# A change to a kernel

A Trainium2 kernel in raw Bass. Each change is traced through the code before it is run; then its result is given, and at the end why.

## The inputs

From the reference program:

~~~python
D_MODEL = 1024
BATCH = 1
SEQ = 1024
DEPTH = 2
N_A_LAYERS = DEPTH // 2
N_B_LAYERS = DEPTH - N_A_LAYERS
POOL_WINDOWS = (2, 4, 8, 16)
N_POOL_GROUPS = len(POOL_WINDOWS)
POOL_GROUP = D_MODEL // N_POOL_GROUPS
HEAD_DIM = 64
N_HEADS = D_MODEL // HEAD_DIM
N_KV_HEADS = 4
GQA_GROUP = N_HEADS // N_KV_HEADS
WINDOW = 128
BLOCK = 128
ROPE_THETA = 10000.0
D_FF = ((8 * D_MODEL + 3 * 256 - 1) // (3 * 256)) * 256
PLE_DIM = 256
RMS_EPS = 1e-6
NEG_INF = -1e30
kernel_name = "yoco_pool_swa_sink_hybrid"
_drawn_inputs = setup_inputs
def setup_inputs(seed: int = 0) -> dict:
    key = jax.random.key(seed)
    ks = jax.random.split(key, 20)
    f32 = jnp.float32
    def nrm(k, shape, fan_in):
        return jax.random.normal(k, shape, f32) * (fan_in ** -0.5)
    def gain(k, shape):
        return 1.0 + 0.05 * jax.random.normal(k, shape, f32)
    return {
        "x": jax.random.normal(ks[0], (BATCH, SEQ, D_MODEL), f32),
        "p": jax.random.normal(ks[1], (DEPTH, BATCH, SEQ, PLE_DIM), f32),
        "mix_pre_g": gain(ks[2], (DEPTH, D_MODEL)),
        "mix_post_g": gain(ks[3], (DEPTH, D_MODEL)),
        "ffn_pre_g": gain(ks[4], (DEPTH, D_MODEL)),
        "ffn_post_g": gain(ks[5], (DEPTH, D_MODEL)),
        "pool_w": nrm(ks[6], (N_A_LAYERS, N_POOL_GROUPS, POOL_GROUP, POOL_GROUP), POOL_GROUP),
        "pool_scale": 1.0 + 0.1 * jax.random.normal(ks[7], (N_A_LAYERS, D_MODEL), f32),
        "kv_norm_g": gain(ks[8], (D_MODEL,)),
        "w_k": nrm(ks[9], (D_MODEL, N_KV_HEADS * HEAD_DIM), D_MODEL),
        "w_v": nrm(ks[10], (D_MODEL, N_KV_HEADS * HEAD_DIM), D_MODEL),
        "w_q": nrm(ks[11], (N_B_LAYERS, D_MODEL, N_HEADS * HEAD_DIM), D_MODEL),
        "w_o": nrm(ks[12], (N_B_LAYERS, N_HEADS * HEAD_DIM, D_MODEL), N_HEADS * HEAD_DIM),
        "sinks": 0.5 * jax.random.normal(ks[13], (N_B_LAYERS, N_HEADS), f32),
        "w_ff_gate": nrm(ks[14], (DEPTH, D_MODEL, D_FF), D_MODEL),
        "w_ff_up": nrm(ks[15], (DEPTH, D_MODEL, D_FF), D_MODEL),
        "w_ff_down": nrm(ks[16], (DEPTH, D_FF, D_MODEL), D_FF),
        "ple_norm_g": gain(ks[17], (DEPTH, D_MODEL)),
        "w_ple_gate": nrm(ks[18], (DEPTH, D_MODEL, D_MODEL), D_MODEL),
        "w_ple_proj": nrm(ks[19], (DEPTH, PLE_DIM, D_MODEL), PLE_DIM),
    }
def setup_inputs(seed=0):
    import zlib
    import numpy as np
    out = dict(_drawn_inputs(seed))
    spreads = {}
    factors = {'sinks': 8.0, 'ple_norm_g': 6.444}
    for name, (base, spread) in spreads.items():
        noise = np.random.default_rng([zlib.crc32(name.encode()), seed]).standard_normal(out[name].shape)
        drawn = base * np.exp(spread * noise) if base else spread * noise
        out[name] = __import__('jax').numpy.asarray(drawn.astype(out[name].dtype))
    for name, factor in factors.items():
        out[name] = (out[name] * factor).astype(out[name].dtype)
    return out
~~~

## The kernel

This version passes the check below. Parts that the changes do not touch are left out, as marked.

~~~python
from contextlib import ExitStack
import numpy as np
import concourse.bass as bass
from concourse import mybir
P = 128
F32 = mybir.dt.float32
F32R = mybir.dt.float32r
BF16 = mybir.dt.bfloat16
ALU = mybir.AluOpType
ACT = mybir.ActivationFunctionType
AX = mybir.AxisListType
D = 1024
SEQ = 1024
TILES = SEQ // P
PAIRS = TILES // 2
KD = D // P
HALF = 512
HEAD = 64
HEADS = D // HEAD
KV_HEADS = 4
GQA = HEADS // KV_HEADS
# ... lines 22 to 25 left out
GROUPS = D_FF // GROUP
PLE = 256
EPS = 1e-6
NEG = -2.0 ** 103
# ... lines 30 to 33 left out
def constants():
    s, t = np.arange(P)[:, None], np.arange(P)[None, :]
    first, inner, before = [], [], []
    for w in WINDOWS:
        near = (t >= s) & (t - s < w)
        first.append(near / np.minimum(t + 1, w).astype(np.float32) - (s == t))
        inner.append(near / np.float32(w) - (s == t))
        before.append(((t + P - s < w) / np.float32(w))[:, :LONGEST])
    inv = (1.0 / (10000.0 ** (np.arange(0, HEAD, 2, dtype=np.float32) / np.float32(HEAD)))).astype(np.float32)
# ... lines 43 to 58 stand in the diff
    return i + 2
def free(i):
    return i + 1
def trunk(nc, I, out):
    ctx = ExitStack()
    with ctx:
        credited = []
        def sem(name):
            return ctx.enter_context(nc.semaphore(name))
        def sem_c(name):
            s = sem(name)
# ... lines 70 to 72 left out
        class Phase:
            def __init__(self, *events, count=PAIRS):
                self.base = {}
                for e in events:
                    if e not in families:
                        families[e], rounds[e] = [sem_c(f"{e}{p}") for p in range(2)], 0
                    self.base[e] = rounds[e]
# ... lines 80 to 82 left out
            def done(self, e, i):
                return done(self.base[e] + i)
            def free(self, e, i):
                return free(self.base[e] + i)
# ... lines 87 to 96 left out
        ident = sb("ident", [P, P])
        small = sb("small", [P, 64])
# ... lines 99 to 113 left out
        Z = region("Z", 186 * KIB,
# ... lines 115 to 155 left out
                   at(100, ("kT", [P, TILES + 1, KV_HEADS, P], F32), ("V", [P, TILES + 1, GROUP], F32),
                      ("mask", [P, 2, 2 * P], F32),
# ... lines 158 to 160 left out
                   at(164, *[(f"probs{g}", [P, D], F32) for g in range(KV_HEADS)]),
                   at(180, ("post_gain", [P, D], F32)), at(92, ("ple_sig", [P, 2, HALF], F32)),
                   at(180, ("k_rot", [P, KV_HEADS, 2, HEAD], F32), ("rope_a", [P, 256], F32), ("rope_b", [P, 256], F32)),
                   at(180, ("pt1", [P, KD, P], F32)), at(180, ("q_raw", [P, 2, HALF], F32)),
                   at(24, ("turned_cos", [P, SEQ], F32), ("turned_sin", [P, SEQ], F32)))
        A = B = DD = E = Z
        raw = [Z[f"raw{i}"] for i in range(SLOTS)]
        pool_raw, pool_xn = [Z["pool_raw0"], Z["pool_raw1"]], [Z["pool_xn0"], Z["pool_xn1"]]
        xn, tmp = [Z["xn0"], Z["xn1"]], Z["tmp"]
        xt_hi, xt_lo = [DD["xt0_hi"], DD["xt1_hi"]], [DD["xt0_lo"], DD["xt1_lo"]]
        post_gain = E["post_gain"]
        kT, V = B["kT"], B["V"]
        qo = B["qo"]
# ... lines 174 to 180 stand in the diff
        sums = Z["sums"]
        sink_exp = Z["sink_exp"]
        sinks_placed = Z["sinks_placed"]
        recip = Z["recip"]
        placed = Z["sums_placed"]
        ps = ctx.enter_context(nc.psum_tensor("ps", [P, 8, HALF], F32))
        def banks(b, n=2):
            return ps[:, b:b + n, :].rearrange("p b c -> p (b c)")
# ... lines 189 to 195 left out
        for name, count in (("ple0", 10), ("kv", 4), ("mask", 1), ("q", 8), ("o", 8), ("ple1", 10)):
            BASE[name] = n
            n += count
        raw_loaded = [sem(f"raw_loaded{i}") for i in range(SLOTS)]
        pool_raw_loaded = [sem(f"pool_raw_loaded{j}") for j in range(2)]
        pool_w_hi, pool_w_ready = sem("pool_weight_hi_done"), sem("pool_weights_ready")
        hi_done = sem("weight_hi_done")
        w_ready = sem("weights_ready")
        def loaded(base, j, g=0):
            return raw_loaded[(base + j) % SLOTS], 16 * ((base + j) // SLOTS + 1 + g)
# ... lines 206 to 210 left out
        def load_unit(sp, base, j, src, g=0):
            if not isinstance(g, int) or base + j + 6 * g >= SLOTS:
                sp.wait_ge(w_ready, base + j + 6 * g - SLOTS + 1)
            slot = raw[(base + j) % SLOTS]
            sp.dma_start(shape_of(src, slot), src).then_inc(loaded(base, j)[0], 16)
        def cut_hi(act, base, j, dst, g=0, columns=slice(0, D)):
            s, value = loaded(base, j, g)
            act.wait_ge(s, value)
            act.activation(dst, shape_of(dst, raw[(base + j) % SLOTS][:, columns]), ACT.Copy).then_inc(hi_done, 1)
        def cut_lo(dve, base, j, dst_hi, dst_lo, g=0):
            dve.wait_ge(hi_done, base + j + 6 * g + 1)
            dve.tensor_tensor(dst_lo, shape_of(dst_lo, raw[(base + j) % SLOTS]), dst_hi.bitcast(F32),
                              ALU.subtract).then_inc(w_ready, 1)
        def cut_hi_scaled(act, base, j, dst, columns):
# ... lines 225 to 227 left out
            for n, scale in enumerate(columns):
                last = act.activation(dst[:, n, :], raw[(base + j) % SLOTS][:, n * width:(n + 1) * width], ACT.Copy,
                                      scale=scale)
            last.then_inc(hi_done, 1)
        def cut_lo_scaled(dve, base, j, dst_hi, dst_lo, columns):
            dve.wait_ge(hi_done, base + j + 1)
# ... lines 234 to 243 left out
        consts_loaded = sem("consts_loaded")
        first_consts_loaded = sem("first_consts_loaded")
        pool_consts_loaded = sem("pool_consts_loaded")
        w_pool_scaled = sem("w_pool_scaled")
        x_loaded = [sem(f"x_loaded{t}") for t in range(TILES)]
        gain_loaded = sem("gain_loaded")
        post_gain_loaded = sem("post_gain_loaded")
        consts_set = sem("consts_set")
# ... lines 252 to 255 left out
        S = {}
# ... lines 257 to 267 left out
        pool_gain_loaded = sem("pool_gain_loaded")
        p_loaded = [sem(f"p_loaded{p}") for p in range(2)]
        stored = sem("stored")
        def tile(i, p):
            return bass.ds((2 * i + p) * D, D)
        def square_sum(act, s, i, p, ready=None):
# ... lines 274 to 276 left out
            act.activation(xn[p][:, :], H[:, tile(i, p)], ACT.Square, scale=D ** -0.5, accum_out=ssum[p]).then_inc(s["ssum"][p], 1)
        def inv_rms(pool, s, i, p, sums_, mean_, rstd_, names=("ssum", "mean", "rstd")):
            pool.wait_ge(s[names[0]][p], s.done(names[0], i))
            pool.tensor_tensor(mean_, sums_, eps, ALU.add).then_inc(s[names[1]][p], 1)
            pool.wait_ge(s[names[1]][p], s.done(names[1], i))
            pool.tensor_tensor(rstd_, mean_, minus_half, ALU.pow).then_inc(s[names[2]][p], 1)
        def normed(dve, s, i, p, row=gain, xn=xn):
            dve.wait_ge(s["rstd"][p], s.done("rstd", i))
            dve.scalar_tensor_tensor(out=xn[p][:, :], in0=H[:, tile(i, p)], scalar=rstd[p], in1=row[:, :],
                                     op0=ALU.mult, op1=ALU.mult).then_inc(s["xn"][p], 1)
        def t_banks_read(pe, s, i, p):
            pe.wait_ge(s["lo"][1 - p], s.done("lo", i) if p else s.free("lo", i))
        def scaled(dve, s, i, p):
            dve.wait_ge(s["rstd"][p], s.done("rstd", i))
            dve.tensor_scalar(xn[p][:, :], H[:, tile(i, p)], rstd[p], None, ALU.mult).then_inc(s["xn"][p], 1)
# ... lines 292 to 297 left out
        def turned_hi(act, s, i, p, dst):
# ... lines 299 to 301 left out
            act.activation(dst, banks(0).rearrange("p (k c) -> p k c", k=KD), ACT.Copy).then_inc(s["hi"][p], 1)
# ... lines 303 to 310 left out
        def staggered(eng, parts, before=(), after=(), head=True, tail=True, unrolled=False):
# ... lines 312 to 351 left out
        def add_post(dve, s, i, p):
            src = banks(2 + 2 * p)
            dve.wait_ge(s["rstd2"][p], s.done("rstd2", i))
            dve.scalar_tensor_tensor(out=src, in0=src, scalar=rstd2[p], in1=post_gain[:, :],
                                     op0=ALU.mult, op1=ALU.mult).then_inc(s["scaled"][p], 1)
            dve.wait_ge(s["scaled"][p], s.done("scaled", i))
            dve.tensor_tensor(H[:, tile(i, p)], H[:, tile(i, p)], src, ALU.add).then_inc(s["added"][p], 1)
# ... lines 359 to 370 left out
        def fn_rms(pool, L, i, p):
            n = TILES * L + 2 * i + p
            pool.wait_ge(FN["ssum"], done(n))
            pool.tensor_tensor(mean_f, ssum_f, eps, ALU.add).then_inc(FN["mean"], 1)
            pool.wait_ge(FN["mean"], done(n))
            pool.tensor_tensor(rstd_f, mean_f, minus_half, ALU.pow).then_inc(FN["rstd"], 1)
        def fn_normed(dve, L, i, p):
# ... lines 378 to 380 left out
            dve.scalar_tensor_tensor(out=tmp[:, :], in0=H[:, tile(i, p)], scalar=rstd_f, in1=gain[:, :],
                                     op0=ALU.mult, op1=ALU.mult).then_inc(FN["xn"], 1)
# ... lines 383 to 397 left out
        def fn_raw(act, L, i, p):
            n = 2 * i + p
            act.wait_ge(FN["turned"], done(TILES * L + n))
            if n < 4:
                act.activation(piece(t_raw[1], n), ps[:, 6, :], ACT.Copy)
                act.activation(piece(t_raw[4], n), ps[:, 7, :], ACT.Copy).then_inc(FN["raw"], 1)
            else:
                act.activation(piece(t_raw[3], n - 4), ps[:, 6, :], ACT.Copy)
                act.activation(piece(xb["b22"][0], n - 4), ps[:, 7, :], ACT.Copy).then_inc(FN["hi"], 1)
        def fn_hi(act, L, i, p):
            n = 2 * i + p
            if n < 4:
                act.wait_ge(FN["raw"], 1 + 4 * L + n + 1)
                act.activation(piece(xb["b11"][0], n), piece(t_raw[1], n), ACT.Copy)
                act.activation(piece(xb["b21"][0], n), piece(t_raw[4], n), ACT.Copy).then_inc(FN["hi"], 1)
# ... lines 413 to 452 left out
        def row_load(eng, dst, src, s):
            eng.dma_start(dst[:, :], src.partition_broadcast(P)).then_inc(s, 16)
        gain_columns = {name: [gain[:, 8 * n + k:8 * n + k + 1] for k in range(KD)] for n, name in enumerate(("kv", "q"))}
        def column_load(eng, name, src):
            n = ("kv", "q").index(name)
            eng.dma_start(gain[:, 8 * n:8 * n + 8], src.rearrange("(k p) -> p k", p=P), allow_slow_non_contiguous=True).then_inc(gain_loaded, 16)
# ... lines 459 to 487 left out
        def pool_normed(act, i, p):
# ... lines 489 to 494 left out
            act.activation(pool_xn[p][:, :], H[:, tile(i, p)], ACT.Copy, scale=rstd[p]).then_inc(s["xn"][p], 1)
        W = {n: (Z[f"{n.lower()}_hi"], Z[f"{n.lower()}_lo"]) for n in ORDER}
        X = {"A11": xb["b11"], "S3": xb["t3"], "S2": xb["t2"], "A12": xb["b21"], "S1": xb["t1"], "A22": xb["t4"],
# ... lines 498 to 514 left out
        F = {
            "product": sem_c("ffn_product_ready"), "copied": sem_c("ffn_bank_copied"),
            "form_loaded": {n: sem(f"ffn_loaded_{n.lower()}") for n in W_RAW},
            "form_sum": {e: sem_c(f"ffn_form_summed_{e}") for e in ("vector", "pool")},
            "form_hi": sem_c("ffn_form_hi_done"), "form": {e: sem_c(f"ffn_form_ready_{e}") for e in ("vector", "pool")},
            "wd_loaded": [sem(f"ffn_loaded_down{t}") for t in range(2)], "wd_sum": sem("ffn_down_form_summed"),
            "wd_hi": sem("ffn_down_hi_done"), "wd": sem("ffn_down_weights_ready"),
            "t_hi": sem("ffn_x_form_hi_done"), "t": sem("ffn_x_form_ready"),
            "silu": sem_c("ffn_silu_done"),
            "up0": sem_c("ffn_up0_done"), "up1": sem_c("ffn_up1_done"), "act": sem_c("ffn_act_done"),
            "late_sum": sem("ffn_last_form_summed"), "late_form": sem("ffn_last_form_ready"),
            "d_sum": sem("ffn_act_form_summed"), "d_hi": sem("ffn_act_form_hi_done"), "d_form": sem("ffn_act_form_ready"),
            "down": sem("ffn_down_product_ready"), "d_copied": sem("ffn_down_bank_copied"), "summed": sem("ffn_down_summed"),
            "spilled": sem("ffn_spilled"), "back": [sem(f"ffn_back_loaded{j}") for j in range(TILES)],
            "ssum2": sem("ffn_out_ssum"), "mean2": sem("ffn_out_mean"), "rstd2": sem("ffn_out_rstd"),
            "scaled": sem("ffn_out_scaled"),
# ... lines 531 to 703 left out
        def d_copy_first(act, L, g, h, j):
# ... lines 705 to 708 left out
            act.activation(ps[:, (5, 7)[j], :], ps[:, (4, 3)[j], :], ACT.Copy).then_inc(F["d_copied"], 1)
        def d_copy_u(act, L, g, h, j):
# ... lines 711 to 713 left out
            act.activation(ps[:, (6, 3)[j], :], ps[:, (5, 7)[j], :], ACT.Copy).then_inc(F["d_copied"], 1)
        def quarters(x):
            return x.rearrange("p (q c) -> p q c", q=2)
        def d_his(act, L, g, h, batches=range(4)):
# ... lines 718 to 720 left out
            for b in batches:
                act.wait_ge(made[0], made[1] + (2, 2, 3, 4)[b])
                if b == 0:
                    act.activation(ac[0][:, :, :], ac[1][:, :, :], ACT.Copy).then_inc(F["d_hi"], 1)
                if b == 1:
                    a1 = ab[1][:, 0:2, :] if h == 0 else act_late[:, :, 0:QUARTER]
                    act.activation(ab[0][:, 0:2, :], a1, ACT.Copy).then_inc(F["d_hi"], 1)
                if b == 2 and h == 0:
                    act.activation(ab[0][:, 2:4, :], ab[1][:, 2:4, :], ACT.Copy).then_inc(F["d_hi"], 1)
                if b == 2 and h == 1:
                    act.activation(ab[0][:, 2, :], ab[1][:, 2, :], ACT.Copy)
                    act.activation(ab[0][:, 3, :], act_late[:, 1, QUARTER:], ACT.Copy).then_inc(F["d_hi"], 1)
                if b == 3:
                    act.activation(s4[0][:, :], s4[1][:, :], ACT.Copy).then_inc(F["d_hi"], 1)
# ... lines 735 to 765 left out
        def copy_u(act, L, g, t):
            act.wait_ge(F["product"], nth("S2", L, g, t))
            act.wait_ge(F["up0"], 1 + tau(L, g, t))
            act.activation(ps[:, 2, :], ps[:, 1, :], ACT.Copy).then_inc(F["copied"], 1)
# ... lines 770 to 840 left out
        def form_sum(eng, name, L, g, t):
            other, op = {"S3": ("A21", ALU.subtract), "S1": ("A21", ALU.add), "S2": ("S3", ALU.subtract),
                         "S4": ("S2", ALU.subtract)}[name]
            eng.wait_ge(F["form_loaded"][name], 16 * (tau(L, g, t) + 1))
            if name == "S4":
                eng.wait_ge(*ready("S2", L, g, t))
            if other == "A21":
                eng.wait_ge(F["form_loaded"]["A21"], 16 * (tau(L, g, t) + 1))
            else:
                eng.wait_ge(*summed("S1" if name == "S2" else other, L, g, t))
# ... lines 851 to 888 left out
        def form_lo(eng, name, L, g, t):
            eng.wait_ge(F["form_hi"], nth_hi(name, L, g, t))
            if name == "S3":
                eng.wait_ge(*summed("S2", L, g, t))
            eng.tensor_tensor(W[name][1][:, :, :], form_raw(name), W[name][0][:, :, :].bitcast(F32),
                              ALU.subtract).then_inc(ready(name, L, g, t)[0], 1)
        def up_second_half(dve, L, g, t):
# ... lines 896 to 901 left out
            dve.tensor_tensor(act_late[:, t, :], ps[:, 1, :], m7[:, :], ALU.add).then_inc(F["up1"], 1)
        def up_first_half(dve, L, g, t):
# ... lines 904 to 906 left out
            dve.tensor_tensor(up0[:, :], ps[:, 2, :], m7[:, :], ALU.add).then_inc(F["up0"], 1)
        def times_up(dve, L, g, t, h):
# ... lines 909 to 911 left out
            if h == 0:
                a, up0 = ab_raw[:, t:t + 3:2, :], up0_last if is_last(g, t) else m7
                dve.tensor_tensor(a, quarters(up0[:, :]), a, ALU.mult).then_inc(F["act"], 1)
            else:
                a = act_late[:, t, :]
                dve.tensor_tensor(a, m7[:, :], a, ALU.mult).then_inc(F["act"], 1)
        def d_sums(eng, L, g, h, forms=range(4)):
# ... lines 919 to 926 left out
            for k in forms:
                if k == 0:
                    eng.wait_ge(F["act"], 1 + 2 * tau(L, g, 1) + h + 1)
                    if not late:
                        eng.wait_ge(F["down"], PRODUCTS * (u + 1))
                    eng.tensor_tensor(s3, a11, a21, ALU.subtract).then_inc(made, 1)
                if k == 1:
                    eng.tensor_tensor(s1, a21, a22, ALU.add).then_inc(made, 1)
                if k == 2:
                    eng.wait_ge(made, count + 2)
                    eng.tensor_tensor(s2, a22, s3, ALU.subtract).then_inc(made, 1)
                if k == 3:
                    eng.wait_ge(made, count + 3)
                    eng.tensor_tensor(s4[:, :], a12, s2, ALU.subtract).then_inc(made, 1)
        def d_los(eng, L, g, h):
# ... lines 942 to 945 left out
            eng.wait_ge(made, count + 4)
            eng.wait_ge(F["d_hi"], 4 * u + 1)
            eng.tensor_tensor(ac[1][:, :, :], ac[2][:, :, :], ac[0][:, :, :].bitcast(F32), ALU.subtract).then_inc(form, 1)
            eng.wait_ge(F["d_hi"], 4 * u + 2)
            a1 = ab[2][:, 0:2, :] if h == 0 else act_late[:, :, 0:QUARTER]
            eng.tensor_tensor(ab[1][:, 0:2, :], a1, ab[0][:, 0:2, :].bitcast(F32), ALU.subtract).then_inc(form, 1)
            eng.wait_ge(F["d_hi"], 4 * u + 3)
# ... lines 953 to 959 left out
            eng.wait_ge(F["d_hi"], 4 * u + 4)
            eng.tensor_tensor(s4[1][:, :], s4[2][:, :], s4[0][:, :].bitcast(F32), ALU.subtract).then_inc(form, 1)
        def d_adds(dve, L, g, h, first_group=False, between=None):
            u, bank_of, begun = half_of(L, g, h), {x[:2]: x[2] for x in DOWN}, set()
            for k, (name, j, q, c) in enumerate(ADDS):
# ... lines 965 to 970 left out
                else:
                    dve.tensor_tensor(dst, dst, src, ALU.add).then_inc(F["summed"], 1)
                if between:
                    between(k)
        def ffn_dve_first(dve, L):
# ... lines 976 to 991 left out
            t_lo(3, slice(3, 4), 3, last + 1).then_inc(F["t"], 1)
# ... lines 993 to 996 left out
            t_lo(2, slice(0, 4), 4, last + 4).then_inc(F["t"], 1)
            if L == 0:
                form_lo(dve, "S1", L, g, t)
            t_lo(1, slice(0, 4), 5, last + 4).then_inc(F["t"], 1)
            form_lo(dve, "A22", L, g, t)
            t_lo(4, slice(0, 4), 6, last + 4).then_inc(F["t"], 1)
# ... lines 1003 to 1069 left out
        def ffn_post_rms(pool, L, j):
# ... lines 1071 to 1074 left out
            pool.tensor_tensor(mean2[0], ssum2[0], eps, ALU.add).then_inc(f["mean2"], 1)
# ... lines 1076 to 1079 left out
        def ffn_post(dve, L, j):
# ... lines 1081 to 1084 left out
            dve.scalar_tensor_tensor(out=Hj, in0=Hj, scalar=rstd2[0], in1=post_gain[:, :],
                                     op0=ALU.mult, op1=ALU.mult).then_inc(f["scaled"], 1)
            dve.wait_ge(f["back"][j], 16 * (L + 1))
            dve.wait_ge(f["scaled"], n0 + j + 1)
            dve.tensor_tensor(Hj, Hj, Z[f"back{j}"][:, :], ALU.add).then_inc(post_added[L], 1)
# ... lines 1090 to 1141 left out
        def ple_dve(dve, L, i, p):
            g, s, t = G, S[f"ple{L}"], TILES * L + 2 * i + p
            dve.wait_ge(ple_added[L], 1 + 2 * (2 * i + p))
            for c in range(2):
# ... lines 1146 to 1150 left out
                dve.tensor_tensor(tmp[:, c * HALF:(c + 1) * HALF], ps[:, 6 + c, :], ple_sig[:, c, :],
                                  ALU.mult).then_inc(g["prod"][c], 1)
            for c in range(2):
                dve.wait_ge(g["prod"][c], done(t))
                dst = H[:, bass.ds((2 * i + p) * D + c * HALF, HALF)]
                dve.tensor_tensor(dst, dst, tmp[:, c * HALF:(c + 1) * HALF], ALU.add).then_inc(ple_added[L], 1)
# ... lines 1157 to 1161 left out
        def p_hi(act, L, i, p):
# ... lines 1163 to 1165 left out
            act.activation(pT[p][0][:, :, :], p_raw[p][:, :, :], ACT.Copy).then_inc(s["p_hi"][p], 1)
# ... lines 1167 to 1175 left out
        v_copied = sem("v_copied")
        rope_step = sem("rope_step")
        kv_zeroed = sem("kv_zeroed")
# ... lines 1179 to 1203 left out
        def kv_act(act, i, p):
            act.wait_ge(s_kv["k_turned"][p], s_kv.done("k_turned", i))
            act.activation(kT[:, bass.ds(2 * i + p + 1, 1), :, :].rearrange("p a b c -> p (a b c)"),
                           ps[:, 6 + p, :], ACT.Copy).then_inc(k_copied[p], 1)
        def rope(dve, base, src1, src2, c, s, dst1, dst2, ta, tb, bank_read, n=1):
            dve.tensor_tensor(ta, src1, c, ALU.mult).then_inc(rope_step, 1)
            dve.tensor_tensor(tb, src2, s, ALU.mult).then_inc(rope_step, 1)
            dve.wait_ge(rope_step, base + 2)
            dve.tensor_tensor(dst1[0], dst1[1](ta), dst1[1](tb), ALU.subtract).then_inc(rope_step, 1)
            dve.wait_ge(rope_step, base + 3)
            dve.tensor_tensor(ta, src2, c, ALU.mult).then_inc(rope_step, 1)
            dve.tensor_tensor(tb, src1, s, ALU.mult).then_inc(rope_step, 1)
            dve.wait_ge(rope_step, base + 5)
            dve.tensor_tensor(dst2[0], dst2[1](ta), dst2[1](tb), ALU.add).then_inc(bank_read, 1)
# ... lines 1218 to 1236 left out
        q_product, q_copied, q_rot = sem_c("q_product_ready"), sem_c("q_copied"), sem_c("q_rotated")
        Q_STEPS = [(2 * g + s, h) for g in range(KV_HEADS) for h in range(2) for s in range(2)]
        LAST_Q = len(Q_STEPS) - 1
# ... lines 1240 to 1243 left out
        def q_pe(pe, n):
# ... lines 1245 to 1253 left out
            if n >= 4:
                pe.wait_ge(q_rot, done(n - 4))
# ... lines 1256 to 1259 left out
        def q_copy(act, n):
# ... lines 1261 to 1265 left out
            act.activation(q_raw[:, n % 2, :], q_bank(n), ACT.Copy).then_inc(q_copied, 1)
        def q_swap(sp, n):
            sp.wait_ge(q_copied, done(n))
            if n >= 2:
                sp.wait_ge(q_rot, done(n - 2))
# ... lines 1271 to 1273 left out
        def q_times_cos(dve, n):
# ... lines 1275 to 1278 left out
            dve.tensor_tensor(q_bank(n), q_bank(n), turned_cos[:, h * HALF:(h + 1) * HALF], ALU.mult).then_inc(rope_step, 1)
        def q_rotated(dve, n):
            b, h = Q_STEPS[n]
            dve.wait_ge(q_swapped[n % 2], 16 + 64 * (n // 2 + 1))
            dve.tensor_tensor(q_other(n), q_other(n), turned_sin[:, h * HALF:(h + 1) * HALF], ALU.mult).then_inc(rope_step, 1)
            dve.wait_ge(rope_step, 5 * TILES + 2 * n + 2)
            dve.tensor_tensor(qo[:, 4 * h:4 * h + 4, b * P:(b + 1) * P], q_bank(n).rearrange("p (t c) -> p t c", c=P),
                              q_other(n).rearrange("p (t c) -> p t c", c=P), ALU.add).then_inc(q_rot, 1)
# ... lines 1287 to 1301 left out
        STEPS_A = TILES * KV_HEADS
        probs = [DD[f"probs{g}"] for g in range(KV_HEADS)]
        pt = [tmp[:, :].rearrange("p (k c) -> p k c", k=KD), E["pt1"]]
        mask = B["mask"]
        neg_sinks_set = sem("neg_sinks_set")
        at_scores, at_neg_max, at_gap = [sem(f"att_{x}") for x in ("scores", "neg_max", "sink_gap")]
        at_probs, at_sum, at_recip, at_normed = [sem(f"att_{x}") for x in ("probs", "sum", "recip", "normed")]
        at_turned, at_pv, at_out = [sem(f"att_{x}") for x in ("p_turned", "pv", "out")]
        at_pt_even, at_pt_odd = [sem(f"att_pt_{x}") for x in ("even", "odd")]
        def scores(pe, n):
            t, g, par = n // 4, n % 4, n % 2
            pe.wait_ge(q_rot, done(4 * g + 1 + 2 * (t // PAIRS)))
            if n >= 2:
                pe.wait_ge(at_probs, n - 1)
            for m in range(GQA):
                half = slice(HEAD * (m % 2), HEAD * (m % 2 + 1))
                k = GQA // 2 * g + m // 2
# ... lines 1319 to 1336 stand in the diff
            act.wait_ge(at_gap, n + 1)
            if n >= 4:
# ... lines 1339 to 1384 stand in the diff
            pe.wait_ge(at_pt_odd, n + 1)
            if n == 0:
                pe.wait_ge(q_rot, done(LAST_Q - 1))
            if n == 1:
                pe.wait_ge(q_rot, done(LAST_Q))
            if n >= 2:
                pe.wait_ge(at_out, n - 1)
            by_block = pt[n % 2].rearrange("p (m b) c -> p m b c", b=2)
            for b in range(2):
                for r in range(2):
                    last = pe.matmul(ps[HEAD * r:HEAD * (r + 1), 6 + g % 2, (g // 2) * 256:(g // 2 + 1) * 256
                                        ].rearrange("p (m c) -> p m c", m=2),
                                     V[:, t + b, g * HEAD:(g + 1) * HEAD], by_block[:, 2 * r:2 * r + 2, b, :],
                                     start=(b == 0), stop=(b == 1))
            last.then_inc(at_pv, 1)
        def att_out(act, n):
            t, g = n // 4, n % 4
            act.wait_ge(at_pv, n + 1)
            act.activation(qo[:, t, g * 256:(g + 1) * 256], ps[:, 6 + g % 2, (g // 2) * 256:(g // 2 + 1) * 256], ACT.Copy
# ... lines 1404 to 1407 left out
        def o_hi(act, i, p):
            if isinstance(i, int) and i == 0:
                act.wait_ge(at_turned, STEPS_A)
            act.wait_ge(at_out, 8 * i + 4 * p + 4)
            act.wait_ge(s_o["used"][p], s_o.free("used", i))
            act.activation(xt_hi[p][:, :, :].rearrange("p k c -> p (k c)"),
                           qo[:, bass.ds(2 * i + p, 1), :].rearrange("p a b -> p (a b)"), ACT.Copy).then_inc(s_o["hi"][p], 1)
# ... lines 1415 to 1421 left out
        def o_first_hi(pool):
            pool.wait_ge(at_out, KV_HEADS)
# ... lines 1424 to 1432 left out
        def o_pe_first(pe, blocks):
            for k in blocks:
                if k == 0:
                    pe.wait_ge(s_o["lo"][0], s_o.done("lo", 0))
                    pe.wait_ge(at_probs, STEPS_A)
# ... lines 1438 to 1455 left out
        def _(sp):
# ... lines 1457 to 1465 left out
            sp.dma_start(ident[:, :], I["identity"]).then_inc(pool_consts_loaded, 16)
# ... lines 1467 to 1508 left out
            def ple_loads(L):
                base, last = BASE[f"ple{L}"], (GROUPS - 1, 1)
                def load_back(j):
                    sp.dma_start(Z[f"back{j}"][:, :], spill[L][:, j * D:(j + 1) * D]).then_inc(F["back"][j], 16)
                for k in range(SLOTS):
                    sp.wait_ge(F["product"], nth("A11" if (base + k) % SLOTS < 4 else "S3", L, *last))
# ... lines 1515 to 1583 left out
            sp.wait_ge(q_rot, done(LAST_Q))
# ... lines 1585 to 1596 left out
        def _(pool):
# ... lines 1598 to 1626 left out
            def first_sums(L):
                return at_last(lambda i, p: ffn_pool_first(pool, L))
            staggered(pool, [(3, rms("pool")), (0, first_sums(0)), (-1, fn(0)), (0, rms_post("pool"))],
                      tail=False, unrolled=True)
            ffn(0)
            staggered(pool, [(2, rms("ple0")), (3, post(0))], after=[(2, rms("kv"))], head=False, unrolled=True)
            for p in range(2):
                pool.wait_ge(S["ple0"]["used"][p], S["ple0"].done("used", PAIRS - 1))
# ... lines 1635 to 1642 stand in the diff
                    o_first_lo(pool)
            staggered(pool, [(0, first_sums(1)), (-1, fn(1)), (0, rms_post("o"))], head=False, tail=False)
            ffn(1)
            staggered(pool, [(2, rms("ple1")), (3, post(1))], head=False, unrolled=True)
        @block.scalar
        def _(act):
            def gain_row(name, src):
                row_load(act, gain, src, gain_loaded)
# ... lines 1651 to 1655 left out
            def pool_cut(i, p):
                for j in range(2):
                    act.wait_ge(w_pool_scaled, j + 1)
                    dst = w_pool[0][:, 4 * j:4 * j + 4, :]
                    act.activation(dst, shape_of(dst, pool_raw[j]), ACT.Copy).then_inc(pool_w_hi, 1)
# ... lines 1661 to 1719 left out
            def ple(L):
# ... lines 1721 to 1730 left out
                staggered(act, [(1, lambda i, p: slot_hi(act, s, i, p)), (1, lambda i, p: p_hi(act, L, i, p)),
# ... lines 1732 to 1734 left out
                          after=kv_parts if L == 0 else (), head=False, unrolled=True)
            def both_gains(i, p):
                for par in range(2):
                    act.wait_ge(S["ple0"]["xn"][par], S["ple0"].done("xn", PAIRS - 1))
# ... lines 1739 to 1742 left out
            def kv_cuts(i, p):
                n = 2 * i + p
                if n == 0:
                    cut_hi(act, BASE["mask"], 0, mask[:, 0, :], columns=slice(0, 2 * P))
# ... lines 1747 to 1756 left out
            staggered(act, kv_parts, head=False, unrolled=True)
# ... lines 1758 to 1767 left out
                if n in (13, 14):
                    softmax_exp(act, n - 11)
            act.wait_ge(w_ready, BASE["q"] + KD)
            gain_row("ffn1", I["ffn_pre_g"][1])
            for n in range(STEPS_A):
                if 2 <= n < STEPS_A - 2:
                    softmax_exp(act, n + 2)
                if n == STEPS_A - 1:
# ... lines 1776 to 1782 stand in the diff
                        o_cut_hi(k)
            for n in range(STEPS_A - 2, STEPS_A):
                att_out(act, n)
            def o_cuts(i, p):
                for k in range(EARLY + 1, KD):
                    o_cut_hi(k)
            def o_gain(i, p):
                act.wait_ge(at_pv, STEPS_A)
# ... lines 1791 to 1800 left out
        def _(dve):
# ... lines 1802 to 1808 left out
            def pool_cut(i, p):
                dve.wait_ge(pool_gain_loaded, 16)
                for j in range(2):
                    dve.wait_ge(pool_raw_loaded[j], (32, 16)[j])
                    for k in range(4):
                        w = pool_raw[j][:, k * GROUP:(k + 1) * GROUP]
                        g = 2 * j + k // 2
                        last = dve.scalar_tensor_tensor(out=w, in0=w, scalar=B["pool_gain"][:, 4 * j + k:4 * j + k + 1],
                                                        in1=B["scale_row"][:, g * GROUP:(g + 1) * GROUP],
                                                        op0=ALU.mult, op1=ALU.mult)
# ... lines 1819 to 1890 left out
            def kv_cuts(i, p):
                n = 2 * i + p
                if n == 0:
                    dve.wait_ge(hi_done, BASE["mask"] + 1)
                    dve.tensor_copy(mask[:, 1, :], raw[BASE["mask"] % SLOTS][:, 2 * P:4 * P]).then_inc(w_ready, 1)
# ... lines 1896 to 1903 left out
            def first_maximum():
                in_place = sinks[:, :].rearrange("p (g b a) -> p g a b", b=2, a=2)
                dve.tensor_scalar(neg_sinks.rearrange("p (g a b) -> p g a b", a=2, b=2), in_place, -1.0, None, ALU.mult
# ... lines 1907 to 1910 left out
                dve.wait_ge(hi_done, BASE["mask"] + 1)
                softmax_max(dve, 0)
# ... lines 1913 to 1917 left out
            staggered(dve, kv_parts, head=False, tail=False, unrolled=True)
            for n in range(LAST_Q):
# ... lines 1920 to 1922 left out
                if n in (13, 14):
                    softmax_max(dve, n - 11)
# ... lines 1925 to 1927 left out
                if n == 10:
                    softmax_max(dve, 1)
                if n in (10, 13, 14):
                    softmax_recip(dve, max(n - 12, 0))
            q_times_cos(dve, LAST_Q)
            def o_cut_lo(k):
                cut_lo(dve, BASE["o"], k, *[w[:, k, :] for w in w_o])
            def o_cuts(i, p):
# ... lines 1936 to 1948 stand in the diff
                dve.wait_ge(h_back, 16 + 16 * TILES)
                dve.wait_ge(post_gain_loaded, 16 * POSTG["o"])
                dve.wait_ge(gain_loaded, 16 * GAIN["ffn1"])
            staggered(dve, [(0, at_first(o_cuts)), (1, not_first(lambda i, p: o_lo(dve, i, p))),
                            (-1, at_first(rows_ready)), (-1, lambda i, p: add_post(dve, s_o, i, p)),
                            (-2, fn_parts(1)), (-1, lambda i, p: fn_normed(dve, 1, i, p)),
                            (-2, fn_late_parts(1)), (0, first_forms(1))], tail=False, unrolled=True)
            ffn(1)
            ple(1)
        @block.tensor
        def _(pe):
            pe.wait_ge(first_consts_loaded, 16)
            def pool_products(i, p):
# ... lines 1962 to 1965 left out
                for g in range(len(WINDOWS)):
                    for k in range(2):
                        last = product(pe, banks(2 + 2 * p)[:, g * GROUP:(g + 1) * GROUP],
# ... lines 1969 to 2032 left out
    I = {}
    for name, a in arrays.items():
        I[name] = nc.dram_tensor(f"in_{name}", a.shape, _mybir.dt.from_np(a.dtype), kind="ExternalInput").ap()
# ... lines 2036 to 2039 left out
~~~

## The check

Each version is built for the chip and then run in the instruction-level simulator with its race detector on. The run must end, and the outputs must be finite and agree with the reference within bounds. A version can fail by a data race, a semaphore race, a deadlock, NaN or inf, wrong values, a read of memory that it has not written, or a refusal by the build. The simulator fills memory that was never written with NaN and refuses most reads of bytes that still belong to an earlier tile.

## Change 1, to the kernel above

~~~diff
--- before.py
+++ after.py
@@ -43,16 +43,14 @@
     angle = np.arange(SEQ, dtype=np.float32)[:, None] * inv[None, :]
     turned_angle = angle.T
     angle = angle.reshape(TILES, P, HEAD // 2).transpose(1, 0, 2)
-    q, k = np.arange(P)[:, None], np.arange(-P, P)[None, :]
-    valid = (q - k >= 0) & (q - k < P)
-    mask = np.stack([np.where(valid & (k >= 0), 0.0, NEG), np.where(valid, 0.0, NEG)], axis=1)
+    r, c = np.arange(P)[:, None], np.arange(P)[None, :]
     out = {
         "identity": np.eye(P),
         "band_first": np.stack(first, 1), "band_inner": np.stack(inner, 1), "band_before": np.stack(before, 1),
         "rope_cos": np.cos(angle), "rope_sin": np.sin(angle),
         "turned_cos": np.tile(np.cos(turned_angle), (4, 1)),
         "turned_sin": np.tile(np.concatenate([-np.sin(turned_angle), np.sin(turned_angle)]), (2, 1)),
-        "mask_unit": np.concatenate([mask[:, 0], mask[:, 1], np.zeros((P, D - 4 * P))], axis=1),
+        "mask_unit": np.concatenate([r > c, np.zeros((P, P)), r < c, np.full((P, P), NEG), np.zeros((P, D - 4 * P))], axis=1),
     }
     return {k: np.ascontiguousarray(v, dtype=np.float32) for k, v in out.items()}
 def done(i):
@@ -174,7 +172,7 @@
         ssum, mean, rstd = [[small[:, 2 * n + p:2 * n + p + 1] for p in range(2)] for n in range(3)]
         ssum2, mean2, rstd2 = [[small[:, 6 + 2 * n + p:7 + 2 * n + p] for p in range(2)] for n in range(3)]
         minus_half, eps = small[:, 12:13], small[:, 13:14]
-        neg_row_max = [small[:, 16 + 4 * p:20 + 4 * p] for p in range(2)]
+        row_max = [small[:, 16 + 4 * p:20 + 4 * p] for p in range(2)]
         neg_sinks = small[:, 44:60]
         neg_max = [small[:, 24 + 4 * p:28 + 4 * p] for p in range(2)]
         sink_gap = [small[:, 32 + 4 * p:36 + 4 * p] for p in range(2)]
@@ -1319,18 +1317,33 @@
                 last = pe.matmul(ps[:, 2 * par + m % 2, (m // 2) * 256:(m // 2 + 1) * 256].rearrange("p (b c) -> p b c", b=2),
                                  qo[half, t, k * P:(k + 1) * P], kT[half, t:t + 2, g, :], start=True, stop=True)
             last.then_inc(at_scores, 1)
-        def softmax_max(dve, n):
-            t, g, par = n // 4, n % 4, n % 2
+        at_selected, at_row_max, at_copied = [sem(f"att_{x}") for x in ("selected", "row_max", "p_copied")]
+        from_before, take_before, nothing = [mask[:, k // 2, (k % 2) * P:(k % 2 + 1) * P] for k in (0, 2, 3)]
+        def all_heads(x):
+            return x.unsqueeze(1).to_broadcast([P, GQA, P])
+        def score_blocks(n):
+            by_head = banks(2 * (n % 2)).rearrange("p (m b c) -> p m b c", b=2, c=P)
+            return by_head[:, :, 0, :], by_head[:, :, 1, :]
+        def softmax_select(dve, n):
+            before, own = score_blocks(n)
+            dve.wait_ge(at_scores, n + 1)
+            dve.copy_predicated(own, all_heads(take_before).bitcast(mybir.dt.uint32), before if n >= KV_HEADS else all_heads(nothing)
+                                ).then_inc(at_selected, 1)
+        def softmax_row_max(dve, n):
+            dve.wait_ge(at_selected, n + 1)
+            dve.tensor_reduce(row_max[n % 2], score_blocks(n)[1], AX.X, ALU.max).then_inc(at_row_max, 1)
+        def softmax_shift(dve, n):
+            g, par = n % 4, n % 2
             gs = slice(GQA * g, GQA * (g + 1))
-            dve.wait_ge(at_scores, n + 1)
-            for m in range(GQA):
-                head = banks(2 * par)[:, m * 256:(m + 1) * 256]
-                last = dve.tensor_tensor_reduce(head, head, mask[:, min(t, 1), :], -HEAD ** -0.5,
-                                                neg_sinks[:, GQA * g + m:GQA * g + m + 1], ALU.add, ALU.min,
-                                                neg_max[par][:, m:m + 1])
-            last.then_inc(at_neg_max, 1)
+            dve.wait_ge(at_row_max, n + 1)
+            dve.scalar_tensor_tensor(out=neg_max[par], in0=row_max[par], scalar=-HEAD ** -0.5, in1=neg_sinks[:, gs],
+                                     op0=ALU.mult, op1=ALU.min).then_inc(at_neg_max, 1)
             dve.wait_ge(at_neg_max, n + 1)
             dve.tensor_tensor(sink_gap[par], sinks_placed[:, gs], neg_max[par], ALU.add).then_inc(at_gap, 1)
+        def softmax_max(dve, n):
+            softmax_select(dve, n)
+            softmax_row_max(dve, n)
+            softmax_shift(dve, n)
         def softmax_exp(act, n):
             g, par = n % 4, n % 2
             gs = slice(GQA * g, GQA * (g + 1))
@@ -1339,46 +1352,60 @@
                 act.wait_ge(at_turned, n - 3)
             act.activation(sink_exp[:, gs], sink_gap[par], ACT.Exp)
             for m in range(GQA):
-                sl = slice(m * 256, (m + 1) * 256)
-                last = act.activation(probs[g][:, sl], banks(2 * par)[:, sl], ACT.Exp, scale=-1.0,
+                last = act.activation(probs[g][:, m * P:(m + 1) * P], score_blocks(n)[1][:, m, :], ACT.Exp, scale=HEAD ** -0.5,
                                       bias=neg_max[par][:, m:m + 1], accum_out=sums[:, GQA * g + m:GQA * g + m + 1])
             last.then_inc(at_probs, 1)
-        def softmax_recip(dve, n):
+        def softmax_sum(dve, n):
             gs = slice(GQA * (n % 4), GQA * (n % 4 + 1))
             dve.wait_ge(at_probs, n + 1)
             dve.tensor_tensor(placed[:, gs], sums[:, gs], sink_exp[:, gs], ALU.add).then_inc(at_sum, 1)
+        def softmax_reciprocal(dve, n):
+            gs = slice(GQA * (n % 4), GQA * (n % 4 + 1))
             dve.wait_ge(at_sum, n + 1)
             dve.reciprocal(recip[:, gs], placed[:, gs]).then_inc(at_recip, 1)
+        def softmax_recip(dve, n):
+            softmax_sum(dve, n)
+            softmax_reciprocal(dve, n)
         def softmax_norm(pool, n):
             g = n % 4
             gs = slice(GQA * g, GQA * (g + 1))
-            by_head = probs[g][:, :].rearrange("p (h k) -> p h k", h=GQA)
+            by_head = probs[g][:, 0:GQA * P].rearrange("p (h k) -> p h k", h=GQA)
             pool.wait_ge(at_recip, n + 1)
-            pool.tensor_tensor(by_head, by_head, recip[:, gs].unsqueeze(2).to_broadcast([P, GQA, 2 * P]), ALU.mult
+            pool.tensor_tensor(by_head, by_head, recip[:, gs].unsqueeze(2).to_broadcast([P, GQA, P]), ALU.mult
                                ).then_inc(at_normed, 1)
         def turn_probs(pe, n):
             pe.wait_ge(at_normed, n + 1)
             if n == 0:
                 pe.wait_ge(q_rot, done(LAST_Q - 2))
-            for k in range(8):
-                if n >= 1 and k % 4 == 0:
-                    pe.wait_ge((at_pt_even, at_pt_odd)[k // 4], n)
-                last = pe.transpose(banks(4)[:, k * P:(k + 1) * P], probs[n % 4][:, k * P:(k + 1) * P], ident[:, :])
+            if n >= 2:
+                pe.wait_ge(at_pt_even, n - 1)
+                pe.wait_ge(at_pt_odd, n - 1)
+            for m in range(GQA):
+                last = pe.transpose(ps[:, 4 + n % 2, m * P:(m + 1) * P], probs[n % 4][:, m * P:(m + 1) * P], ident[:, :])
             last.then_inc(at_turned, 1)
-        def probs_copy_even(dve, n):
+        def pt_free(eng, n):
+            if n == 0:
+                eng.wait_ge(q_rot, done(11))
+            elif n == 1:
+                eng.wait_ge(q_rot, done(LAST_Q))
+            else:
+                eng.wait_ge(at_pv, n - 1)
+        def turned_block(n):
+            return ps[:, 4 + n % 2, :].rearrange("p (m c) -> p m c", c=P)
+        def block_of(n, b):
+            return pt[n % 2].rearrange("p (m b) c -> p m b c", b=2)[:, :, b, :]
+        def probs_before(dve, n):
             dve.wait_ge(at_turned, n + 1)
-            if n >= 2:
-                dve.wait_ge(at_pv, n - 1)
-            dve.tensor_copy(pt[n % 2][:, 0:4, :].rearrange("p a b -> p (a b)"), ps[:, 4, :]).then_inc(at_pt_even, 1)
-        def probs_copy_odd(act, n):
+            pt_free(dve, n)
+            dve.tensor_tensor(block_of(n, 0), turned_block(n), all_heads(from_before), ALU.mult).then_inc(at_pt_even, 1)
+        def probs_copy(act, n):
             act.wait_ge(at_turned, n + 1)
-            if n == 0:
-                act.wait_ge(q_rot, done(11))
-            elif n == 1:
-                act.wait_ge(q_rot, done(LAST_Q))
-            else:
-                act.wait_ge(at_pv, n - 1)
-            act.activation(pt[n % 2][:, 4:8, :].rearrange("p a b -> p (a b)"), ps[:, 5, :], ACT.Copy).then_inc(at_pt_odd, 1)
+            pt_free(act, n)
+            act.activation(block_of(n, 1), turned_block(n), ACT.Copy).then_inc(at_copied, 1)
+        def probs_own(pool, n):
+            pool.wait_ge(at_copied, n + 1)
+            pool.affine_select(block_of(n, 1), block_of(n, 1), pattern=[[0, GQA], [1, P]], compare_op=ALU.is_ge, fill=0.0, base=0,
+                               channel_multiplier=-1).then_inc(at_pt_odd, 1)
         def values(pe, n):
             t, g = n // 4, n % 4
             pe.wait_ge(at_pt_even, n + 1)
@@ -1635,8 +1662,11 @@
             pool.memset(kT[:, 0, :, :], 0.0).then_inc(kv_zeroed, 1)
             pool.memset(V[:, 0, :], 0.0).then_inc(kv_zeroed, 1)
             staggered(pool, [(2, rms("kv"))], head=False)
+            softmax_norm(pool, 0)
             for n in range(STEPS_A):
-                softmax_norm(pool, n)
+                if n + 1 < STEPS_A:
+                    softmax_norm(pool, n + 1)
+                probs_own(pool, n)
                 if n == STEPS_A // 2:
                     o_first_hi(pool)
                 if n == STEPS_A // 2 + 2:
@@ -1776,7 +1806,7 @@
                     o_cut_hi(EARLY)
                 if n >= 2:
                     att_out(act, n - 2)
-                probs_copy_odd(act, n)
+                probs_copy(act, n)
                 if n == 0:
                     act.wait_ge(q_product, done(LAST_Q))
                     for k in range(EARLY):
@@ -1936,13 +1966,19 @@
                 for k in range(EARLY + 1, KD):
                     o_cut_lo(k)
             for n in range(STEPS_A):
-                if 2 <= n < STEPS_A - 1:
-                    softmax_recip(dve, n + 1)
-                if 0 < n < STEPS_A - 3:
-                    softmax_max(dve, n + 3)
-                probs_copy_even(dve, n)
                 if n == 0:
                     q_rotated(dve, LAST_Q)
+                norm, score = 2 <= n < STEPS_A - 1, 0 < n < STEPS_A - 3
+                if norm:
+                    softmax_sum(dve, n + 1)
+                if score:
+                    softmax_select(dve, n + 3)
+                if norm:
+                    softmax_reciprocal(dve, n + 1)
+                if score:
+                    softmax_row_max(dve, n + 3)
+                    softmax_shift(dve, n + 3)
+                probs_before(dve, n)
                 if n + 3 >= STEPS_A:
                     o_cut_lo(n + 3 - STEPS_A)
             def rows_ready(i, p):
~~~

### Trace

1. The hunks, in order.
 - `constants`: `mask_unit` becomes four 128-column blocks (`r > c`, zeros, `r < c`, `NEG`) plus 512 zeros.
 - `small[:, 16:24]` is renamed `row_max`.
 - `softmax_max` becomes select, row maximum and shift, with semaphores `at_selected`, `at_row_max`; `at_copied` is declared beside them. Exp reads only the own block, with scale 1/8.
 - `softmax_recip` is split. `softmax_norm` covers 4x128 columns.
 - `turn_probs` writes one bank, `4 + n % 2`. `probs_before` (DVE), `probs_copy` (ACT) and `probs_own` (Pool) fill `pt`.
 - Pool and DVE loops are reordered. `q_rotated(dve, LAST_Q)` moves ahead of the first `pt` write.

2. Mask layout. `cut_hi` moves columns 0:256 into `mask[:, 0, :]`, and `tensor_copy` moves 256:512 into `mask[:, 1, :]`. So k=0 gives `from_before` = (r>c), k=2 gives `take_before` = (r<c), and k=3 gives `nothing` = NEG. The total is 4*128+512 = 1024 columns, one raw row of D.

3. Window arithmetic. For query r, own key c is valid when c <= r. Previous-block key c has distance r-c+128, valid below 128, so c > r. Exactly one of the two is valid at every column. Overwriting own with before where r<c therefore holds all 128 keys. Row 0 keeps own key 0 and before keys 1..127; row 127 keeps only own keys. For n<4 (t=0) the overwritten columns become NEG. Exp of about -2^100 is 0, with no infinity, since 2^103/8 fits fp32.

4. Operand legality of `copy_predicated`. The output is PSUM. The inputs are an SBUF mask and, for n>=4, PSUM `before`: one PSUM tensor input. For n<4 both inputs are SBUF, starting at partition 0. The predicate bits are 0x3F800000 or 0, a 4-byte view of an fp32 tile. Output and data occupy alternate 128-column blocks, so they do not overlap.

5. Who wrote `mask[:, 1]` before n=0? Earlier the first step read only `mask[:, 0]`; now it reads `take_before` and `nothing`. `first_maximum` shows `dve.wait_ge(hi_done, BASE["mask"] + 1)`, which covers ACT's half alone. The DVE copy increments `w_ready`, and the Trainium skill says program order does not make a DVE read-after-write safe. However, select first executes `dve.wait_ge(at_scores, n + 1)`. Scores 0 waits for `q_rot`, which needs q products made from the split q weights, cut after the mask unit (`"mask"` precedes `"q"` in `BASE`, and its count is 1). The exact PE wait on `w_ready` is left out. The split q weights cannot be consumed validly without it, so the mask copy is ordered before the read.

6. Shift. `tensor_reduce` on [P,4,128] gives `row_max[par]` [P,4]. Then min(row_max * -1/8, neg_sinks) equals the old accumulated minimum. Exp computes exp(s/8 + neg_max), the same value as before. `at_selected`, `at_row_max`, `at_neg_max` reach n+1 once per step and chain the DVE dependencies.
 Reuse at n=2: select waits for `at_scores` 3; scores(2) waited for `at_probs` 1, so exp(0) has read `neg_max[0]`, `sink_gap[0]` and banks 0,1. The read of `row_max[0]` in step 0 is covered by `at_neg_max` 1.

7. Sum and reciprocal. The select placed between them touches neither `placed` nor `recip`, and the reciprocal still waits for `at_sum`. Norm multiplies `probs[g][:, 0:512]`, exactly the columns exp wrote at `m * P`, and the same ones PE transposes. No stale upper half is read.

8. Transposed bank. The q banks: values(0) writes bank 6 after q_rot 14 and values(1) bank 7 after q_rot 15. The old turn_probs(0) wrote 4 and 5 after `done(LAST_Q - 2)`, i.e. step 13. New n=0 writes bank 4 after that same wait; n=1 writes bank 5 behind it on PE. n=2 rewrites bank 4 after `at_pt_even` 1 and `at_pt_odd` 1; the latter follows `at_copied` 1, so both readers of step 0 are finished. n=31 waits for 30 of each, covering step 29 on bank 5.

9. Do DVE and ACT collide in that bank? Both wait for `at_turned` n+1 and then for the same counts in `pt_free`, then each reads `ps[:, 4 + n % 2, :]`; nothing orders the two reads. The old code gave bank 4 to DVE and bank 5 to ACT. The Trainium skill's PSUM page states that two engines on one bank and quadrant collide on silicon, reads against reads included. The check, though, is a simulator race detector. Neither access writes PSUM, and the bytes' values do not depend on read order. Whether its bank-conflict rule counts a read pair is not shown, so this stays open as the main risk.

10. Turned layout. Partition is key, column is query. `from_before` keeps key > query, the complement of own. `affine_select` evaluates -key + query >= 0 and keeps key <= query. Its pattern [[0,4],[1,128]] matches [P,4,128]. For t=0 the before block has zero probabilities where kept, and V block 0 is zeroed. `block_of` b=0 and b=1 interleave as 2m+b, which is what `by_block[:, 2 * r:2 * r + 2, b, :]` reads.

11. `pt` ordering. ACT writes block 1, Pool waits for `at_copied` n+1, edits it in SBUF, then increments `at_pt_odd`. Values waits for both counts n+1. Reuse waits for `at_pv` n-1, i.e. values(n-2). DVE writes disjoint block 0. Pool never touches PSUM. For values(31), `at_pt_odd` 32 implies the ACT copies are done, so later PE writes to banks 4,5 are behind them.

12. Deadlock at the start. Does DVE `probs_before(1)` wait for its own later work? It needs q_rot 15, and `q_rotated(dve, LAST_Q)` now comes before `probs_before(0)`. It needs the swap, which needs q_copied 15 and q_rot 13. `q_times_cos(dve, LAST_Q)` already stands before the loop, so the product cannot depend on the first even copy. The SP queue around the swap is left out.

13. Deadlock in the middle, n=10. Pool runs norm(11) then own(10). Norm(11) needs recip(11), issued by DVE ahead of before(10); that needs exp(11), issued in ACT iteration 9, which needs turned(7) and gap(11) from DVE iteration 8. None needs own(10). Turn(12) needs own(10), which Pool runs before norm(12). Recips 0,1,2 come before the loop. At n=31 no norm is issued, and own(31) needs only copy(31). PE's loop order is left out, but DVE's old order already demanded scores(n+3) before values(n). Pool's extra side work at n=16 waits for `at_out` 4, long reached.

14. Weighing. Algebra, layout, counts and reuse waits all agree. The riskiest new access is the simultaneous ACT and DVE read of bank `4 + n % 2`, a collision by the chip's rule but a pair of reads to a race detector. Its writes are closed by `pe.wait_ge(at_pt_even, n - 1)` and `pe.wait_ge(at_pt_odd, n - 1)`. The forecast is a pass, with a bank conflict as the main alternative.

Verdict before the run: it passes the check (chance of passing: 68 in 100).

### Result

The version failed with a data race.

~~~text
PsumBankConflict: PSUM bank conflict (core 0): DVE READ(ps) and the earlier Activation READ(ps) both use PSUM bank 4, partitions 0-31, and nothing orders them: the earlier instruction is Activation instruction #743 and engine DVE is only synchronized with Activation instructions through #741.
Prior Instruction I-2704 : ACT Activation wait:S[q_rotated]>=13 out=[dt.float32@tmp_set+128:[[1024, 128], [256, 4], [1, 128]]] in=[dt.float32@ps_set+2048:[[4096, 128], [1, 512]], 0, 1, 0] func=ActivationFunctionType.Copy  update:S[att_p_copied]++1
Current Instruction I-5343 : DVE TensorTensor wait:S[q_rotated]>=13 out=[dt.float32@tmp_set:[[1024, 128], [256, 4], [1, 128]]] in=[dt.float32@ps_set+2048:[[4096, 128], [1, 512]], dt.float32@mask_set:[[512, 128], [0, 4], [1, 128]]] op=AluOpType.mult  update:S[att_pt_even]++1
~~~

## Trying a fix

Step 9 found this pair of reads and left open whether the check counts it. It does: in `PsumBankConflict`, instruction #743 is `probs_copy(0)` reading bank 4, and the DVE `mult` is `probs_before(0)`, synchronized with Activation only through #741. One read must wait for the other; Pool needs the copy, so DVE waits.

~~~diff
--- before.py
+++ after.py
@@ -1397,4 +1397,5 @@
         def probs_before(dve, n):
             dve.wait_ge(at_turned, n + 1)
+            dve.wait_ge(at_copied, n + 1)
             pt_free(dve, n)
             dve.tensor_tensor(block_of(n, 0), turned_block(n), all_heads(from_before), ALU.mult).then_inc(at_pt_even, 1)
~~~

`at_copied` n+1 is raised by the ACT copy of step n, so every DVE read of bank `4 + n % 2` follows it. The new risk is a cycle: ACT iteration n needs gap(n+2) from DVE iteration n-1 and values(n-2), neither of which needs `probs_before(n)`. The score banks stay ordered by `at_gap` and `at_probs`. A later conflict in a left-out line is the main remaining risk, so a pass is likely. Chance of passing: 83 in 100.

The patched version passed the check.

The run confirms that ordering the step's two reads of its bank removes the conflict and that the added wait closes no cycle; the patched version was not run on a chip. It cures the fault. It gives up the overlap of the two reads, and DVE's later work now queues behind the ACT copy. The `at_turned` wait left in `probs_before` has become redundant. The argument made before the run against a cycle also rests on PE's loop order, which is left out; the completed run is what settles it.

## Why change 1 failed

The rule that decides the case is that two engines may not use one PSUM bank and quadrant with nothing ordering them, reads against reads included. It comes from the check's message and from the Trainium skill's PSUM page. Before the change DVE read `ps[:, 4, :]` and ACT read `ps[:, 5, :]`, so the wait on `at_turned` that they shared was harmless.

A chip would be harmed if the reads overlapped: that page reports error `PSUM_COLLISION` and mostly wrong data for colliding reads.

The trace in hindsight. Step 9 found the real place and cited the rule that decides it. It then discounted the finding because "Neither access writes PSUM", and left open whether the check counts a pair of reads. The page defines such a conflict by bank and quadrant, whatever the accesses are, and that was reason enough to forecast a failure. Equal stored values do not make the reads safe, because the page measures corrupted reads.

Step 14 repeated the error by calling it "a pair of reads to a race detector" and ranking it below a pass. The bank reuse in step 8 and the iteration counts in step 13 recount correctly.

To carry over. When a change makes two engines use the same PSUM bank and quadrant, by reads or by writes, look for a chain of semaphore waits that orders the two accesses. A common wait on the producer does not, and read against read already counts as a bank conflict.
